# A change to a kernel

A Trainium2 kernel in raw Bass. Each change is traced through the code before it is run; then its result is given, and at the end why.

## The inputs

From the reference program:

~~~python
D_MODEL = 1024
BATCH = 1
SEQ = 128
DEPTH = 1
DEC_BATCH = 1
DEC_SEQ = 512
PAST_LEN = 128
GRID_W = 64
CONV_WIDTH = D_MODEL // 2
DN_HEADS = 4
DN_DK = (D_MODEL // 2) // DN_HEADS
DN_DV = (D_MODEL // 2) // DN_HEADS
DN_KEY = DN_HEADS * DN_DK
DN_VAL = DN_HEADS * DN_DV
CHUNK = 64
D_FF = 2816
N_MOD = 9
EPS = 1e-6
PROJ_DIM = 3 * CONV_WIDTH + 2 * DN_KEY + 2 * DN_VAL + 4 * DN_HEADS
SPLITS = [CONV_WIDTH, 2 * CONV_WIDTH, 3 * CONV_WIDTH,
          3 * CONV_WIDTH + 2 * DN_KEY + DN_VAL,
          3 * CONV_WIDTH + 2 * DN_KEY + 2 * DN_VAL]
kernel_name = "hybrid_conv_gdn_macaron_diffusion_step"
_drawn_inputs = setup_inputs
def setup_inputs(seed: int = 0) -> dict:
    key = jax.random.key(seed)
    ks = jax.random.split(key, 24)
    nrm = lambda k, shape, s: jax.random.normal(k, shape, jnp.float32) * s
    gain = lambda k, shape: 1.0 + 0.02 * jax.random.normal(k, shape, jnp.float32)
    dt = jnp.exp(jax.random.uniform(ks[15], (DEPTH, 2, DN_HEADS), jnp.float32,
                                    np.log(1e-3), np.log(1e-1)))
    return {
        "x_prompt": nrm(ks[0], (BATCH, SEQ, D_MODEL), 1.0),
        "x_sample": nrm(ks[1], (DEC_BATCH, DEC_SEQ, D_MODEL), 1.0),
        "state_dn_fwd": nrm(ks[2], (DEC_BATCH, DEPTH, DN_HEADS, DN_DK, DN_DV), 1.0),
        "state_dn_bwd": nrm(ks[3], (DEC_BATCH, DEPTH, DN_HEADS, DN_DK, DN_DV), 1.0),
        "c": nrm(ks[4], (DEC_BATCH, D_MODEL), 1.0),
        "c_ctx": nrm(ks[5], (D_MODEL,), 1.0),
        "w_ada": nrm(ks[6], (DEPTH, D_MODEL, N_MOD * D_MODEL), 0.5 * D_MODEL ** -0.5),
        "b_ada": nrm(ks[7], (DEPTH, N_MOD * D_MODEL), 0.02),
        "norm_ffn1": gain(ks[8], (DEPTH, D_MODEL)),
        "w_ffn1_in": nrm(ks[9], (DEPTH, D_MODEL, 2 * D_FF), D_MODEL ** -0.5),
        "w_ffn1_out": nrm(ks[10], (DEPTH, D_FF, D_MODEL), D_FF ** -0.5),
        "norm_mix": gain(ks[11], (DEPTH, D_MODEL)),
        "w_mix_in": nrm(ks[12], (DEPTH, D_MODEL, PROJ_DIM), D_MODEL ** -0.5),
        "conv_w": nrm(ks[13], (DEPTH, 3, CONV_WIDTH), 3 ** -0.5),
        "dn_conv_w": nrm(ks[14], (DEPTH, 3, 2 * DN_KEY + DN_VAL), 3 ** -0.5),
        "dn_a_log": jnp.log(jax.random.uniform(ks[16], (DEPTH, 2, DN_HEADS), jnp.float32, 1.0, 16.0)),
        "dn_dt_bias": dt + jnp.log(-jnp.expm1(-dt)),
        "dn_norm": gain(ks[17], (DEPTH, DN_DV)),
        "w_mix_out": nrm(ks[18], (DEPTH, CONV_WIDTH + DN_VAL, D_MODEL), (CONV_WIDTH + DN_VAL) ** -0.5),
        "norm_ffn2": gain(ks[19], (DEPTH, D_MODEL)),
        "w_ffn2_in": nrm(ks[20], (DEPTH, D_MODEL, 2 * D_FF), D_MODEL ** -0.5),
        "w_ffn2_out": nrm(ks[21], (DEPTH, D_FF, D_MODEL), D_FF ** -0.5),
        "norm_final": gain(ks[22], (D_MODEL,)),
    }
def setup_inputs(seed=0):
    import zlib
    import numpy as np
    out = dict(_drawn_inputs(seed))
    spreads = {}
    factors = {'state_dn_bwd': 2.887,
     'norm_ffn1': 8.0,
     'dn_norm': 64.0,
     'norm_ffn2': 21.738,
     'norm_final': 7.935}
    for name, (base, spread) in spreads.items():
        noise = np.random.default_rng([zlib.crc32(name.encode()), seed]).standard_normal(out[name].shape)
        drawn = base * np.exp(spread * noise) if base else spread * noise
        out[name] = __import__('jax').numpy.asarray(drawn.astype(out[name].dtype))
    for name, factor in factors.items():
        out[name] = (out[name] * factor).astype(out[name].dtype)
    return out
~~~

## The kernel

This version passes the check below. Parts that the changes do not touch are left out, as marked.

~~~python
from contextlib import ExitStack
import numpy as np
import concourse.bass as bass
from concourse import mybir
F32 = mybir.dt.float32
F32R = mybir.dt.float32r
BF16 = mybir.dt.bfloat16
ALU = mybir.AluOpType
ACT = mybir.ActivationFunctionType
P = 128
D = 1024
KD = D // P
# ... lines 13 to 24 left out
HEADS = 4
# ... lines 26 to 30 left out
BS = 16
# ... lines 32 to 34 left out
GROUPS_DN = 2 * NC
HPL = BPC * (BS * P + BS)
# ... lines 37 to 43 left out
U_MI = U_F1O + 3 * KD
U_MO = U_MI + 28
# ... lines 46 to 51 left out
A_MI = A_F1O + KD
A_MO = A_MI + 28
# ... lines 54 to 63 left out
def constants():
# ... lines 65 to 82 left out
    out[:, C_SUB:C_ROW] = (np.eye(BS) - np.triu(np.ones((BS, BS)), 1)).reshape(1, -1)
    return out
def hybrid_layer(nc, x_prompt, x_sample, state_f, state_b, c, c_ctx, w_ada, b_ada, norm1, w1i, w1o, norm_mix,
# ... lines 86 to 88 left out
    with ctx:
        sem = lambda name: ctx.enter_context(nc.semaphore(name))
        place = {"at": 16512}
        def sb(name, shape, dt, at=None):
            size = int(np.prod(shape[1:])) * (2 if dt == BF16 else 4)
            if at is None:
                at = place["at"]
                place["at"] += (size + 31) // 32 * 32
            return nc.alloc_sbuf_tensor_at(name, shape, dt, offset=at)
        x = sb("x", [P, KD, T], F32)
        at_h = place["at"]
        h_hi = sb("h_hi", [P, KD, T + 2], F32R)
# ... lines 101 to 106 stand in the diff
        at_wlo = place["at"]
        w_lo = sb("w_lo", [P, 2, KD * P], F32R)
        at_sa = place["at"]
# ... lines 110 to 112 left out
        at_ssq = place["at"]
# ... lines 114 to 124 left out
        ones_t = ones[:, 0:1].to_broadcast([P, P])
# ... lines 126 to 149 left out
        B = 4 * T
# ... lines 151 to 169 left out
        sel = sb("sel", [P, 2, 4, HEADS * BS], F32, at=at_g + 36 * B + 4096)
# ... lines 171 to 185 left out
        DT = per("DT")
        Erow, LTp, QKp, qgp = per("Erow"), per("LTp"), per("QKp"), per("qgp")
        spots = [at_g + 20 * B + 2048 * i for i in range(2)]
# ... lines 189 to 195 stand in the diff
        spots = [at_g + 40 * B + 2048 * i for i in range(4)] + [at_h + 2048 * i for i in range(18)] + \
                [at_g + 8 * B + 2048, at_g + 8 * B + 4096, at_g + 40 * B + 8192, at_g + 8 * B]
        one = lambda name: sb(name, [P, HEADS, P], F32, at=spots.pop(0))
# ... lines 199 to 208 left out
        W = per("W")
# ... lines 210 to 212 left out
        d_lt = nc.dram_tensor("d_lt", [(NC + 1) // 2, 2 * HEADS * HPL], F32).ap()
        d_qk, d_qg, d_ke = keep("d_qk", P * CW), keep("d_qg", P * CW), keep("d_ke", P * CW)
        d_sel = nc.dram_tensor("d_sel", [(NC + 1) // 2, 2 * 4 * P * HEADS * BS], F32).ap()
# ... lines 216 to 218 left out
        def view(t, dims):
            return bass.AP(tensor=t.tensor, offset=t.offset, ap=dims)
# ... lines 221 to 260 left out
        PART = (slice(0, TH), slice(TH, T))
        PARTW = (slice(0, TH), slice(TH, T + 2))
# ... lines 263 to 269 left out
        pk_in, solved = sem("pk_in"), sem("solved")
        in_s = in_x[3:5]
        w_in = [sem(f"w_in{s}") for s in range(2)]
        hi_ready, lo_ready, mm_done = sem("hi_ready"), sem("lo_ready"), sem("mm_done")
# ... lines 274 to 289 left out
        def seq(engine):
            count = [0]
            def link(instruction):
                count[0] += 1
                instruction.then_inc(dve_step, 1)
                engine.wait_ge(dve_step, count[0])
# ... lines 296 to 298 left out
        k_mm, u_read, kk_rdy = sem("k_mm"), sem("u_read"), sem("kk_rdy")
# ... lines 300 to 313 left out
        in_sel, st_sel, SEL_ST = pair("in_sel"), sem("st_sel"), 16 * 8
# ... lines 315 to 352 left out
            c0 = chunk(n, d)
            return d == 0 if c0 == 0 or chunk(n, 0) == chunk(n, 1) else n < (c0 if d else NC - c0)
# ... lines 355 to 361 stand in the diff
                        src[64 * d + m * odd:64 * d + m * odd + m, :, :])
            high = d if part == 2 else 1 - d
            return (view(d_sel[b, part * size + 2 * high * BS * BS:], [[BS * BS, 2], [4 * BS * BS, m // 2], [1, BS * BS]]),
                    src[64 * d + high:64 * d + 2 * m:2, :, :])
        block = ctx.enter_context(nc.Block())
        @block.sync
        def _(sp):
            for t in range(NC):
                src = x_prompt[0] if t == 0 else x_sample[0, (t - 1) * P:t * P, :]
                sp.dma_start(xin[:, t, :], src).then_inc(in_x[t], 16)
            def load_w(u, slot, src, kt, wait=True):
                if wait:
                    sp.wait_ge(lo_ready, u - 1)
                sp.dma_start(w_raw[:, slot, 0:kt * P].rearrange("p (k f) -> p k f", k=kt),
                             src).then_inc(w_in[slot], 16)
# ... lines 377 to 398 left out
            for u in range(2):
                load_w(u, u, w_in_v[0][:, :, u * FF:u * FF + P], KD, wait=False)
# ... lines 401 to 455 left out
            def prep_store(g):
# ... lines 457 to 464 left out
                sp.dma_start(view(d_qk[n, d], [[CW, P], [1, CW]]), QKp[d][:, :, :]).then_inc(st_qk[d], 16)
                if i > 0:
                    sp.wait_ge(qg_rdy[d], i)
# ... lines 468 to 481 stand in the diff
                for part in (0, 2) if b == 0 else range(4):
                    for d in range(2):
                        dst, src = solved_part(b, part, d)
                        sp.dma_start(dst, src).then_inc(st_sel, 16)
            def load_sel(n):
                if n > 1:
                    sp.wait_ge(*q_rdy(n - 2, 1))
                sp.wait_ge(st_sel, SEL_ST * (n // 2 + 1))
                for half in range(2):
                    sp.dma_start(sel[:, n % 2, 2 * half:2 * half + 2, :].rearrange("p a (h c) -> p (a h) c", c=BS),
                                 view(d_sel[n // 2, (2 * half * HEADS * chunks_of(n // 2) + n % 2) * P * BS:],
                                      [[BS, P], [chunks_of(n // 2) * P * BS, 2 * HEADS], [1, BS]])
# ... lines 494 to 499 left out
            for n in range(28):
                col = strip_col(n)
                load_w(U_MI + n, n % 2, w_mi_v[:, :, col:col + P], KD)
                if n == 1:
                    sp.wait_ge(mm_done, U_MI)
# ... lines 505 to 509 left out
                    sp.dma_start(sub["mask"][:, :, :], consts[:, C_SUB:C_SUB + BS * BS].rearrange(
                        "p (a b) -> p a b", a=BS)).then_inc(in_tri, 16)
                    sp.dma_start(gsm["adt"][:, 0:8], a_log.rearrange("a b h -> a (b h)").to_broadcast([P, 8])
                                 ).then_inc(in_tri, 16)
                    sp.dma_start(gsm["adt"][:, 8:16], dt_bias.rearrange("a b h -> a (b h)").to_broadcast([P, 8])
                                 ).then_inc(in_tri, 16)
                g = n - PREP0 - 4
                if 0 <= g < GROUPS_DN:
                    prep_store(g)
                if g == 5:
# ... lines 520 to 530 stand in the diff
                                 ).then_inc(in_lev, 16)
# ... lines 532 to 541 stand in the diff
                    sp.wait_ge(w_mm[d], n - 1)
                sp.wait_ge(st_qk[d], 16 * (3 * NC - 2))
                sp.dma_start(ke[d][:, :, :], view(d_ke[n, d], [[CW, P], [1, CW]])).then_inc(in_ke[d], 16)
            def load_o(n, d):
# ... lines 546 to 548 left out
                sp.dma_start(QK[d][:, :, :], view(d_qk[n, d], [[CW, P], [1, CW]])).then_inc(in_qk[d], 16)
                if n > 0:
                    sp.dma_start(qg[d][:, :, :], view(d_qg[n, d], [[CW, P], [1, CW]])).then_inc(in_qk[d], 16)
# ... lines 552 to 554 left out
            for d in range(2):
                load_ke(1, d)
            sp.wait_ge(tok_tr, 10)
# ... lines 558 to 565 stand in the diff
                load_o(n + 1, 0)
                if n + 2 < NC:
# ... lines 568 to 573 stand in the diff
                for b in range(2):
                    load_w(U_F2I + 2 * i + b, b, w_in_v[1][:, :, bass.ds(P * i + b * FF, P)], KD)
            sp.wait_ge(mm_done, U_F2I)
            load_pair(1, S0[1], 0, pair_cols(NP[1]))
            with sp.Fori(2, NP[1]) as i:
                for b in range(2):
                    load_w(U_F2I + 2 * i + b, b, w_in_v[1][:, :, bass.ds(P * i + b * FF, P)], KD)
            load_pairs(1)
            for b, (k0, k1) in enumerate(KO):
                load_w(U_F2O + 3 * KD + b, b % 2, w_out_v[1][:, k0:k1, P * (KD - 1):P * KD], k1 - k0)
# ... lines 584 to 589 left out
        def _(pe):
            def unit(u, slot, kt, hi, lo, a_slot, start=True, stop=True, k0=0, h_wait=None, wide=True,
                     between=lambda k: None):
                to, part = (accw, PARTW) if wide else (acc, PART)
                pe.wait_ge(lo_ready, u + 1)
# ... lines 595 to 606 left out
            def acc_wait(a_half, slot):
                if not (isinstance(a_half, int) and a_half == 0):
                    pe.wait_ge(acc_free[slot], a_half)
# ... lines 610 to 682 left out
            def first_pair():
# ... lines 684 to 689 left out
                for b in range(2):
                    pe.wait_ge(lo_ready, b + 1)
# ... lines 692 to 714 left out
            def swiglu_in(i, u0, a0, after=(lambda: None, lambda: None)):
                for b in range(2):
                    acc_wait(a0 // 2 + i, b)
# ... lines 718 to 737 left out
            def seven(f, s, q):
                X, Y, Z, W = xyzw[q]
# ... lines 740 to 742 left out
                if early:
                    acc_wait(A_OUT[f] // 2 - 2 + (1 if first else 2), 0)
# ... lines 745 to 751 left out
                if early:
                    acc_wait(A_OUT[f] // 2 - 2 + (1 if first else 2), 1)
# ... lines 754 to 786 left out
            def swiglu_out(u0, a0, g0, g_hi, g_lo, before=lambda j: None, after=lambda j: None, upto=KD):
                for j in range(upto):
                    s = j % 2
                    before(j)
                    acc_wait(a0 // 2 + j // 2, s)
# ... lines 792 to 890 left out
            def first_levels(k):
                if k == 2:
                    level_tr(0, 0)
                if k == 5:
                    acc_wait(A_MO // 2, 0)
                    turn_r(0, 0)
            acc_wait(A_MI // 2, 0)
            unit(U_MI, 0, KD, h_hi, h_lo, 0, h_wait=lambda k: (h_rdy, KD + k + 1))
            sum_squares(1)
            acc_wait(A_MI // 2, 1)
            unit(U_MI + 1, 1, KD, h_hi, h_lo, 1)
            spread(1)
            for n in range(2, 28):
                if n == 2:
                    unit(U_MI + n, 0, KD, h_hi, h_lo, 2)
                else:
                    acc_wait(A_MI // 2 + n // 2, n % 2)
# ... lines 908 to 1000 left out
            def o_spread(i):
# ... lines 1002 to 1008 left out
                for h in range(HEADS):
                    last = pe.transpose(hs(ps[4 + i % 3], h), rc[:, HEADS * i + h:HEADS * i + h + 1].to_broadcast([P, P]),
# ... lines 1011 to 1013 left out
            for n in range(-1, NC):
# ... lines 1015 to 1021 left out
                if n == NC - 1:
                    o_squares(0)
                    for d in range(2):
                        for half in range(2):
                            o_product(n, d, half)
# ... lines 1027 to 1033 stand in the diff
                    turn_r(nx, 0)
                    s_product(n, 1)
                    level_x(nx, 1)
                    o_product(n, 0, 0)
                if more:
# ... lines 1039 to 1043 left out
                        tokens(3)
                    turn_r(nx, 1)
                    if n >= 0:
# ... lines 1047 to 1052 stand in the diff
                    level_tr(nx, 2)
                    if n >= 0:
                        o_product(n, 1, 1)
                    if nx < NC - 1:
                        level_x(nx + 1, 0)
            def pair_tile(k, wait=None, units=(0, 1)):
# ... lines 1059 to 1061 left out
                for s in units:
                    wh, wl = (w[:, s, k * P:k * P + P] for w in (w_hi, w_lo))
                    for n, (w, m) in enumerate(((wh, hi), (wh, lo), (wl, hi))):
# ... lines 1065 to 1069 left out
            def mix_out(j):
                s = 2 if j == 2 else j % 2
                pe.wait_ge(lo_ready, U_MO + j + 1)
# ... lines 1073 to 1081 left out
            pe.wait_ge(lo_ready, U_MO + 2)
# ... lines 1083 to 1097 left out
            for j in range(2, KD):
                if j > 2:
                    acc_wait(A_MO // 2 + j // 2, j % 2)
                mix_out(j)
            acc_wait(A_F2I // 2, 0)
            unit(U_F2I, 0, KD, h_hi, h_lo, 0, h_wait=lambda k: (h_rdy, 2 * KD + k + 1))
            sum_squares(2)
            acc_wait(A_F2I // 2, 1)
            unit(U_F2I + 1, 1, KD, h_hi, h_lo, 1, between=lambda k: spread(2) if k == 3 else None)
            unit(U_F2I + 2, 0, KD, h_hi, h_lo, 2)
            acc_wait(A_F2I // 2 + 1, 1)
# ... lines 1109 to 1122 left out
            def part(u, slot, to, t0, t1, k0, k1, start, stop):
                pe.wait_ge(lo_ready, u + 1)
# ... lines 1125 to 1136 left out
            acc_wait(A_F2O // 2 + 3, 1)
# ... lines 1138 to 1140 left out
            acc_wait(A_F2O // 2 + 4, 0)
# ... lines 1142 to 1152 left out
        def _(act):
# ... lines 1154 to 1240 left out
            def part_hi(f, i, v, src):
                if i < 4:
                    act.wait_ge(*tsum(f, i))
                nc.scalar.activation(v[0][:, :, :], src, ACT.Copy).then_inc(vhi, 1)
# ... lines 1245 to 1259 left out
            def operand_hi(s, p, w, src):
                nc.scalar.activation(w[0][:, :], src, ACT.Copy).then_inc(oh_rdy, 1)
# ... lines 1262 to 1277 left out
            def seven(f, s, q, prep=True, before_c11=lambda: None):
                X, Y, Z, W = xyzw[q]
# ... lines 1280 to 1286 left out
                nc.scalar.activation(p1, X, ACT.Copy).then_inc(act_ev, 1)
# ... lines 1288 to 1299 left out
                nc.scalar.activation(c11, X, ACT.Silu).then_inc(act_ev, 1)
# ... lines 1301 to 1395 left out
            def tok(t):
                act.wait_ge(tok_tr, 2 * t + 1)
                if t == 0:
                    act.wait_ge(st_lt, 16 * NC)
                    for d in range(2):
                        act.wait_ge(st_qk[d], 16 * (3 * NC - 2))
                nc.scalar.activation(ktok[:, t, :], ps[4 if t < 2 else 1][:, :], ACT.Copy).then_inc(tok_evA, 1)
# ... lines 1403 to 1421 left out
            for n in range(28):
# ... lines 1423 to 1439 left out
                if n == 25:
                    act.wait_ge(solved, 1)
                    for part in (1, 3):
                        for d in range(2):
                            dst, src = solved_part(0, part, d)
                            act.dma_start(dst, src).then_inc(st_sel, 16)
# ... lines 1446 to 1507 left out
            def w_out(n):
                act.wait_ge(rc_rdy, 2 * n + 2)
                for d in range(2):
                    p0 = 64 * (1 - d)
                    if n > 0:
                        act.wait_ge(v_mm[d], n)
                    nc.scalar.activation(flat(W[d])[p0:p0 + 64], flat(rc_of(n, 1))[p0:p0 + 64], ACT.Copy).then_inc(wc_rdy, 1)
# ... lines 1515 to 1527 left out
            for n in range(-1, NC):
                nx = n + 1
                if n < NC - 1:
# ... lines 1531 to 1557 left out
                    if n == 3:
                        act.wait_ge(st_sel, 3 * SEL_ST)
# ... lines 1560 to 1576 left out
            act.wait_ge(w_in[0], 16 * ((U_MO + 2) // 2) + 16)
# ... lines 1578 to 1658 left out
        def _(dve):
            link = seq(dve)
            def split_lo(u, slot, kt):
                dve.wait_ge(hi_ready, u + 1)
                nc.vector.tensor_tensor(w_lo[:, slot, 0:kt * P], w_raw[:, slot, 0:kt * P],
                                        w_hi[:, slot, 0:kt * P].bitcast(F32), ALU.subtract).then_inc(lo_ready, 1)
# ... lines 1665 to 1674 left out
            def ada_cols(n, base, blocks):
# ... lines 1676 to 1678 left out
                for b in range(blocks):
                    src = adat[:, b * P:b * P + P].rearrange("p (g i) -> p g i", i=32)
# ... lines 1681 to 1692 left out
            def add_squares(m, k, t0=0, t1=T):
                dve.wait_ge(sq_rdy, NC + KD * (m - 1) + k + 1)
                src = (sa, pn)[k % 2][:, t0:t1]
                if k == 0:
                    nc.vector.tensor_copy(ssq[:, :], src).then_inc(ssq_rdy, 1)
                else:
                    dve.wait_ge(ssq_rdy, KD * (m - 1) + k)
                    nc.vector.tensor_tensor(ssq[:, t0:t1], ssq[:, t0:t1], src, ALU.add).then_inc(ssq_rdy, 1)
# ... lines 1701 to 1746 left out
            def normed(f, k):
                if k > 1:
                    dve.wait_ge(*hf_rdy(f, k - 2))
                nc.vector.tensor_tensor(xn[k % 2][:, :], x[:, k, :], rinv[:, 0:T], ALU.mult).then_inc(vsum, 1)
# ... lines 1751 to 1756 left out
            def unit_scaled(f, i, a_slot):
                dve.wait_ge(mm_done, U_IN[f] + i + 1)
                half = a_slot % 2
# ... lines 1760 to 1768 left out
            def part_lo(f, i, v, src):
                dve.wait_ge(*th_rdy(f, i))
                nc.vector.tensor_tensor(v[1][:, :, :], src, v[0][:, :, :].bitcast(F32), ALU.subtract).then_inc(vlo, 1)
            def sums_of(f, s, q, free):
# ... lines 1773 to 1776 left out
                nc.vector.tensor_tensor(S1[2][:, :], rb[:, 0:HW4], rb[:, HW4:], ALU.add).then_inc(sum_rdy, 1)
# ... lines 1778 to 1786 left out
            def operand_lo(s, p, w, src):
                dve.wait_ge(oh_rdy, 7 * s + (p + 1))
                nc.vector.tensor_tensor(w[1][:, :], src, w[0][:, :].bitcast(F32), ALU.subtract).then_inc(op_rdy, 1)
            def gate_pair(f, s):
# ... lines 1791 to 1795 left out
                nc.vector.tensor_tensor(dst, sa[:, 0:T], pn[:, 0:T], ALU.mult).then_inc(gp_rdy, 1)
            def seven(f, s, q, prep=True, before_c21=lambda: None):
                X, Y, Z, W = xyzw[q]
                raw = raw_of(f, s, q)
                first = isinstance(s, int) and s == S0[f]
                if not first:
                    dve.wait_ge(pr_done, 7 * s)
                    nc.vector.tensor_tensor(c12, u2, xyzw[1 - q][3], ALU.add).then_inc(dve_ev, 1)
# ... lines 1804 to 1813 left out
                nc.vector.tensor_tensor(u2, p1, Y, ALU.add).then_inc(dve_ev, 1)
# ... lines 1815 to 1819 left out
                nc.vector.tensor_tensor(u3, u2, Z, ALU.add).then_inc(dve_ev, 1)
# ... lines 1821 to 1826 left out
                nc.vector.tensor_tensor(c22, u3, W, ALU.add).then_inc(dve_ev, 1)
# ... lines 1828 to 1835 left out
                nc.vector.tensor_tensor(c21, u2, Z, ALU.add).then_inc(dve_ev, 1)
# ... lines 1837 to 1843 left out
            def strassen(f):
# ... lines 1845 to 1888 left out
                nc.vector.tensor_tensor(c12, u2, xyzw[1][3], ALU.add).then_inc(dve_ev, 1)
# ... lines 1890 to 1914 left out
            def column_sum(n):
# ... lines 1916 to 1918 left out
                for i in range(2):
# ... lines 1920 to 1923 left out
                    nc.vector.scalar_tensor_tensor(out=to[:, i, :], in0=raw_at(n)[:, :], scalar=silu_c[:, k, i:i + 1],
                                                   in1=to[:, i, :], op0=ALU.mult, op1=ALU.add).then_inc(ac_rdy, 1)
# ... lines 1926 to 1998 left out
            def gates_first():
# ... lines 2000 to 2010 left out
                for d in range(2):
                    nc.vector.tensor_scalar(G["t3"][:, d], ab4[:, 2 * d + 1], -1.0, None, ALU.mult).then_inc(ab_ev, 1)
# ... lines 2013 to 2036 left out
            def prepare(i, d):
# ... lines 2038 to 2050 left out
                nc.vector.tensor_tensor(flat(QKp[d]), ps[7][:, :], flat(DT[d]), ALU.mult).then_inc(qk_rdy[d], 1)
                if d == 1 and i % 2 == 0:
                    for e in range(2):
                        dve.wait_ge(lt_rdy[e], i + 1)
                    if i == 0:
                        nc.vector.tensor_tensor(flat(LTp[1]), flat(LTp[1]), flat(LTp[0]), ALU.add).then_inc(ls_rdy, 1)
                    else:
                        for e in range(2):
                            nc.vector.tensor_tensor(flat(LTp[e]), flat(LTp[e]), flat(LTp[3 - e]), ALU.add).then_inc(ls_rdy, 1)
            def sub_start(b):
                dve.wait_ge(pk_in, 64 * (b + 1))
                if b == 0:
                    dve.wait_ge(in_tri, TRI_IN)
                u, neg, mask = (sub[n] for n in ("u", "n", "mask"))
                xs = x_of[b]
                half = P // 2
                nc.vector.tensor_tensor(neg[0:half, :, :], u[0:half, :, :], mask[0:half, :, :], ALU.mult)
                nc.vector.tensor_tensor(neg[half:P, :, :], u[half:P, :, :].rearrange("p a b -> p b a"),
                                        mask[half:P, :, :], ALU.mult).then_inc(u_read, 1)
                link(nc.vector.tensor_scalar(xs[:, :, :], mask[:, :, :], 0.0, None, ALU.max))
            def sub_rows(j1, j0, b=0):
                neg, xs, tmp = sub["n"], x_of[b], sub["tmp"]
                for j in range(j1, j0 - 1, -1):
                    w = BS - 1 - j
                    link(nc.vector.tensor_tensor(
# ... lines 2076 to 2085 stand in the diff
                if t == 0:
                    dve.wait_ge(st_lt, 16 * NC)
                    for d in range(2):
                        dve.wait_ge(st_qk[d], 16 * (3 * NC - 2))
                nc.vector.tensor_copy(vtok[:, t, :], ps[5][:, :]).then_inc(tok_evB, 1)
            flat = lambda t: t[:, :, :].rearrange("p h j -> p (h j)")
            def update(n, m):
                dve.wait_ge(tr_mm, 3 * n + m + 1)
                for i, (dst, rdy) in enumerate(((re_of(n, m), re_rdy), (rc_of(n, m), rc_rdy))):
# ... lines 2095 to 2098 left out
                    nc.vector.scalar_tensor_tensor(out=flat(dst), in0=ps[7][:, :], scalar=rows[:, 2 * m + i:2 * m + i + 1],
                                                   in1=flat(dst), op0=ALU.mult, op1=ALU.add).then_inc(rdy, 1)
            def rows_add(n):
                dve.wait_ge(rc_rdy, 2 * n + 1)
                for i, dst in enumerate((re_of(n, 1), rc_of(n, 1))):
                    dve.wait_ge(eq_rdy, 2 * n + i + 1)
                    nc.vector.scalar_tensor_tensor(out=flat(dst), in0=flat(Rc[0]), scalar=rows[:, 3 - i:4 - i],
                                                   in1=flat(dst), op0=ALU.mult, op1=ALU.add).then_inc(e_rdy, 1)
            for n in range(28):
# ... lines 2108 to 2111 left out
                if n == 6:
                    dve.wait_ge(in_tri, TRI_IN)
                    nc.vector.tensor_copy(negb[:, :, :], negf[:, :, :])
                    link(nc.vector.tensor_copy(identb[:, :], ident[:, :]))
                if n == 9:
                    gates_first()
                if 0 <= n - PREP0 - 2 < GROUPS_DN:
# ... lines 2119 to 2121 left out
                if n == 8:
                    dve.wait_ge(ab_mm, 1)
                    for b in range(2):
                        last = nc.vector.tensor_tensor(abt[:, PARTW[b]], ps[4 + b][0:2 * NAB, 0:TH + 2 * b],
                                                       rinv[0:2 * NAB, PARTW[b]], ALU.mult)
                    link(last)
                    for g, t0, t1 in GROUPS:
                        last = nc.vector.tensor_scalar(abt[:, t0:t1], abt[:, t0:t1], abt[:, T + g:T + g + 1], None, ALU.add)
                    last.then_inc(ab_ev, 1)
                if 9 <= n <= PREP0:
                    for t in range(2 * (n - 9), min(2 * (n - 9) + 2, NC)):
                        kt = qkv[:, 4:8, t * P:t * P + P]
# ... lines 2134 to 2150 stand in the diff
                elif n <= 12:
                    dve.wait_ge(pb_rdy, n)
                elif n > Z_0:
# ... lines 2154 to 2159 left out
                if n == 0:
                    split_lo(U_MI + 3, 1, KD)
                elif 1 < n < 26:
                    split_lo(U_MI + n + 2, n % 2, KD)
# ... lines 2164 to 2167 left out
                elif n % 3 == 1:
# ... lines 2169 to 2176 left out
                    for w in (0, 2):
                        for t0, t1, far in ((0, TP, 1), (TP, T, GRID_W)):
                            o = slice(t0 + far, t1) if w == 0 else slice(t0, t1 - far)
                            i = slice(t0, t1 - far) if w == 0 else slice(t0 + far, t1)
                            ins = nc.vector.scalar_tensor_tensor(out=cv[:, o], in0=uu[:, i], scalar=tap[w],
                                                                 in1=cv[:, o], op0=ALU.mult, op1=ALU.add)
                        link(ins)
# ... lines 2184 to 2192 left out
                if n == 20:
                    sub_start(0)
                    sub_rows(BS - 2, 9)
                if n == 21:
                    sub_rows(8, 3)
                if n == 23:
# ... lines 2199 to 2212 stand in the diff
            def o_add(i):
                c0 = ODONE[i]
                dve.wait_ge(osq_rdy, i + 1)
                if i == 0:
                    dve.wait_ge(oq_rdy, HEADS)
                nc.vector.tensor_tensor(osq[i % 3][:, :, :], osq[i % 3][:, :, :], qkv[:, 0:4, c0 * P:c0 * P + P], ALU.add
                                        ).then_inc(oq_rdy, 1)
            def w_add(n):
                dve.wait_ge(tr_mm, 3 * n + 3)
                dve.wait_ge(re_rdy, 2 * n + 2)
                for d in range(2):
                    p0 = 64 * d
                    if n > 0:
                        dve.wait_ge(v_mm[d], n)
                    nc.vector.tensor_tensor(flat(W[d])[p0:p0 + 64], flat(re_of(n, 1))[p0:p0 + 64], ps[7][p0:p0 + 64, :], ALU.add
                                            ).then_inc(wa_rdy, 1)
            def new_v(n, d):
# ... lines 2230 to 2232 left out
                beta4 = G["beta"][:, d, chunk(n, d), :].rearrange("p (h a) -> p h a", a=1).to_broadcast([P, HEADS, P])
                nc.vector.tensor_tensor(VN[d][:, :, :], b3(bank[d][1]), beta4, ALU.mult).then_inc(vn_rdy[d], 1)
# ... lines 2235 to 2249 left out
            def o_out(n, d):
# ... lines 2251 to 2254 left out
                nc.vector.tensor_tensor(dst, dst, b3(bank[d][2]), ALU.add).then_inc(o_read[d], 1)
            dve.wait_ge(in_lev, LEV_IN)
            for n in range(-1, NC):
# ... lines 2258 to 2261 left out
                if n == NC - 1:
                    o_add(1)
                    split_lo(U_MO + 1, 1, KD)
                if more:
# ... lines 2266 to 2268 left out
                        for d in range(2):
                            new_state(n, d)
                    if n >= 0:
# ... lines 2272 to 2287 stand in the diff
                    o_add(2)
# ... lines 2289 to 2307 stand in the diff
                nc.vector.tensor_tensor(yo_lo[:, :, c0 * P:c0 * P + P], ot[:, :, c0 * P:c0 * P + P],
                                        yo_hi[:, :, c0 * P:c0 * P + P].bitcast(F32), ALU.subtract).then_inc(yl_rdy, 1)
            def o_scale(i):
# ... lines 2311 to 2315 left out
                nc.vector.tensor_tensor(oc, oc, b3(ps[4 + i % 3]), ALU.mult).then_inc(on_rdy, 1)
# ... lines 2317 to 2319 left out
            for i in range(EARLY, NC):
# ... lines 2321 to 2323 left out
                last = nc.vector.tensor_tensor(oc, oc, zs[:, :, c0 * P:c0 * P + P], ALU.mult)
            link(last)
            dve.wait_ge(hi_ready, U_MO + 3)
            nc.vector.tensor_tensor(w3_lo[:, :], w_raw[:, 0, :], w3_hi[:, :].bitcast(F32), ALU.subtract
                                    ).then_inc(lo_ready, 1)
# ... lines 2329 to 2384 left out
            def scale_row(i, t):
                dve.wait_ge(r_rdy, 7 + i)
                dve.wait_ge(y_ev, KD + 2 * i)
                nc.vector.tensor_scalar(yo[:, t, :], yo[:, t, :], rfin[:, t:t + 1], None, ALU.mult).then_inc(y_fin, 1)
# ... lines 2389 to 2404 left out
        def _(pool):
            G = gsm
            bc = lambda t, d, c0: t[:, d, c0, :].rearrange("p (h a) -> p h a", a=1).to_broadcast([P, HEADS, P])
            rep = lambda m: m.rearrange("p (a j) -> p a j", a=1).to_broadcast([P, HEADS, P])
            def decayed_qk(n, d):
# ... lines 2410 to 2413 left out
                    pool.wait_ge(st_qk[d], 16 * (3 * n - 2))
                nc.gpsimd.tensor_tensor(qgp[d][:, :, :], qkv[:, 0:4, c0 * P:c0 * P + P], Erow[d][:, :, :], ALU.mult)
                nc.gpsimd.tensor_tensor(kep[d][:, :, :], qkv[:, 4:8, c0 * P:c0 * P + P], Erow[d][:, :, :], ALU.mult
                                        ).then_inc(qg_rdy[d], 1)
            for g in range(2, GROUPS_DN):
                decayed_qk(*divmod(g, 2))
            pool.wait_ge(in_lev, LEV_IN)
            blk4 = blk[:, :].rearrange("p (a b c) -> p a b c", a=1, b=BPC).to_broadcast([P, HEADS, BPC, BS])
            def expand(dst, n, i):
                src = sel[:, n % 2, i, :].rearrange("p (h a c) -> p h a c", h=HEADS, a=1)
                return nc.gpsimd.tensor_tensor(dst[:, :, :].rearrange("p h (b c) -> p h b c", c=BS),
                                               src.to_broadcast([P, HEADS, BPC, BS]), blk4, ALU.mult)
            def mask(n, m):
# ... lines 2427 to 2431 left out
                nc.gpsimd.tensor_tensor(NT[i % 2][:, :, :], LT[:, :, :], rep(lev[:, m, :]), ALU.mult).then_inc(lev_rdy, 1)
            def keys(n):
# ... lines 2434 to 2438 left out
                for d in range(2):
# ... lines 2440 to 2442 left out
                    nc.gpsimd.tensor_tensor(kg[d][:, :, :], kt, bc(G["kgs"], d, chunk(n, d)), ALU.mult
                                            ).then_inc(kg_rdy[d], 1)
            for n in range(NC):
                if n == 0:
                    pool.wait_ge(ls_rdy, NC)
                    mask(0, 0)
# ... lines 2449 to 2451 left out
                expand(Tc0, n, 0).then_inc(lev_rdy, 1)
                if n > 0:
# ... lines 2454 to 2459 stand in the diff
                if n > 0:
                    pool.wait_ge(tt_mm, 2 * n - 1)
# ... lines 2462 to 2469 left out
                mask(n, 1)
                mask(n, 2)
# ... lines 2472 to 2478 left out
            for i in range(EARLY):
                oc = ot[:, :, ODONE[i] * P:ODONE[i] * P + P]
                pool.wait_ge(osq_rdy, i + 1)
                nc.gpsimd.tensor_tensor(oc, oc, zs[:, :, ODONE[i] * P:ODONE[i] * P + P], ALU.mult).then_inc(oz_rdy, 1)
# ... lines 2483 to 2502 left out
~~~

## The check

Each version is built for the chip and then run in the instruction-level simulator with its race detector on. The run must end, and the outputs must be finite and agree with the reference within bounds. A version can fail by a data race, a semaphore race, a deadlock, NaN or inf, wrong values, a read of memory that it has not written, or a refusal by the build. The simulator fills memory that was never written with NaN and refuses most reads of bytes that still belong to an earlier tile.

## Change 1, to the kernel above

~~~diff
--- before.py
+++ after.py
@@ -101,6 +101,7 @@
         h_lo = sb("h_lo", [P, KD, T + 2], F32R)
         at_g = place["at"]
         place["at"] += 2 * 4 * KF * T
+        at_wraw = place["at"]
         w_raw = sb("w_raw", [P, 2, KD * P], F32)
         at_whi = place["at"]
         w_hi = sb("w_hi", [P, 2, KD * P], F32R)
@@ -189,7 +190,11 @@
         kep = per("kep")
         sub = {name: sb("sub_" + name, [P, BS, BS], F32, at=at_g + 32 * B + 1024 * i)
                for i, name in enumerate(("u", "n", "x", "xt", "tmp", "mask"))}
-        x_of = (sub["x"], sb("sub_x1", [P, BS, BS], F32, at=at_ssq + 1024), sb("sub_x2", [P, BS, BS], F32, at=at_ssq))
+        xx = sb("sub_xx", [P, 2, BS, BS], F32, at=at_ssq)
+        neg2, tmp2 = (sb(n, [P, 2, BS, BS], F32, at=at_wraw + 2048 * i) for i, n in enumerate(("sub_n2", "sub_tmp2")))
+        u_of = (sub["u"], sub["u"], sb("sub_u2", [P, BS, BS], F32, at=at_g + 36 * B + 8192))
+        x_of = (sub["x"], xx[:, 0, :, :], xx[:, 1, :, :])
+        xt_of = (sub["xt"], sub["xt"], sub["u"])
         early = [at_g + 32 * B + 6144, at_g + 32 * B + 8192, at_g + 36 * B + 6144, at_g + 36 * B + 8192]
         Tc0, NTa, LT, Rc0 = (sb(n, [P, HEADS, P], F32, at=at) for n, at in zip(("Tc0", "NTa", "LT", "Rc0"), early))
         LTp += [sb(f"LTk{d}", [P, HEADS, P], F32, at=early[d]) for d in range(2)]
@@ -355,7 +360,7 @@
         ODONE, EARLY = (0, 3, 2, 4, 1), 3
         def solved_part(b, part, d):
             m, size = 16 * chunks_of(b), P * HEADS * BS * chunks_of(b)
-            src = x_of[b] if (part == 0) == (d == 1) else sub["xt"]
+            src = x_of[b] if (part == 0) == (d == 1) else xt_of[b]
             if part < 2:
                 odd = d if part == 0 else 1 - d
                 return (view(d_sel[b, part * size + odd * BS * BS:], [[2 * BS * BS, m], [1, BS * BS]]),
@@ -468,14 +473,14 @@
                     sp.dma_start(view(d_qg[n, d], [[CW, P], [1, CW]]), qgp[d][:, :, :]).then_inc(st_qk[d], 16)
                     sp.dma_start(view(d_ke[n, d], [[CW, P], [1, CW]]), kep[d][:, :, :]).then_inc(st_qk[d], 16)
             def pack(b):
-                if b > 0:
-                    sp.wait_ge(u_read, b)
+                if b == 1:
+                    sp.wait_ge(u_read, 1)
                 sp.wait_ge(st_lt, 16 * (3, NC, NC)[b])
                 m = 16 * chunks_of(b)
                 for d in range(2):
                     for odd in range(2):
                         p0 = 64 * d + m * odd
-                        sp.dma_start(sub["u"][p0:p0 + m, :, :], view(d_lt[b, odd * (BS * P + BS):], [
+                        sp.dma_start(u_of[b][p0:p0 + m, :, :], view(d_lt[b, odd * (BS * P + BS):], [
                             [2 * (BS * P + BS), m], [P, BS], [1, BS]])).then_inc(pk_in, 16)
             def unpack(b):
                 sp.wait_ge(solved, b + 1)
@@ -520,11 +525,11 @@
                     pack(0)
                 if g == 9:
                     pack(1)
+                    pack(2)
                 if n == 27:
                     unpack(0)
                     load_lt(0)
                     load_sel(0)
-                    pack(2)
                 if n == 18:
                     sp.wait_ge(qn_rdy, NC)
                     sp.dma_start(lev[:, :, :], consts[:, C_LEV:C_LEV + LEVELS * P].rearrange("p (a b) -> p a b", b=P)
@@ -532,10 +537,7 @@
                     sp.dma_start(blk[:, :], consts[:, C_BLK:C_BLK + P]).then_inc(in_lev, 16)
                     sp.dma_start(rows[:, :], consts[:, C_ROW:C_ROW + 8]).then_inc(in_lev, 16)
             w_mo_v = w_mo[0].rearrange("(k p) f -> p k f", p=P)
-            for j in range(2):
-                load_w(U_MO + j, j % 2, w_mo_v[:, :, P * j:P * j + P], KD)
             load_sel(1)
-            unpack(1)
             sp.wait_ge(mm_done, U_MO)
             def load_ke(n, d):
                 if n > 1:
@@ -558,8 +560,10 @@
             for d, state in enumerate((state_f, state_b)):
                 sp.dma_start(Sc[d][:, :, :], state[0, 0].rearrange("h k v -> k h v")).then_inc(in_s[d], 16)
             for n in range(NC - 1):
-                if n == 2:
-                    unpack(2)
+                if n == 0:
+                    unpack(1)
+                    for j in range(2):
+                        load_w(U_MO + j, j % 2, w_mo_v[:, :, P * j:P * j + P], KD)
                 if n + 2 < NC:
                     load_sel(n + 2)
                     load_lt(n + 2)
@@ -568,6 +572,8 @@
                     for d in range(2):
                         load_ke(n + 2, d)
                 load_o(n + 1, 1)
+                if n == 0:
+                    unpack(2)
             for j in range(2, KD):
                 load_w(U_MO + j, j % 2, w_mo_v[:, :, P * j:P * j + P], KD)
             with sp.Fori(0, 2) as i:
@@ -1027,7 +1033,6 @@
                     o_squares(1)
                 if n < 0:
                     tokens(2)
-                    acc_wait(A_MO // 2, 1)
                 elif more:
                     level_tr(nx, 0)
                     s_product(n, 0)
@@ -1047,6 +1052,7 @@
                         w_product(nx, 1, s_of(nx, 1))
                     else:
                         tokens(4)
+                        acc_wait(A_MO // 2, 1)
                     level_x(nx, 2)
                     if n >= 0:
                         o_product(n, 1, 0)
@@ -2076,10 +2082,28 @@
                         tmp[:, 0:w, 0:w], neg[:, j:j + 1, j + 1:BS].to_broadcast([P, w, w]),
                         xs[:, j + 1:BS, j + 1:BS].rearrange("p k i -> p i k"), ALU.mult))
                     link(nc.vector.tensor_reduce(xs[:, j, j + 1:BS], tmp[:, 0:w, 0:w], mybir.AxisListType.X, ALU.add))
+            def both_start():
+                dve.wait_ge(pk_in, 64 * 3)
+                mask, half = sub["mask"], P // 2
+                for i in range(2):
+                    u = u_of[i + 1]
+                    nc.vector.tensor_tensor(neg2[0:half, i, :, :], u[0:half, :, :], mask[0:half, :, :], ALU.mult)
+                    last = nc.vector.tensor_tensor(neg2[half:P, i, :, :], u[half:P, :, :].rearrange("p a b -> p b a"),
+                                                   mask[half:P, :, :], ALU.mult)
+                last.then_inc(u_read, 1)
+                nc.vector.tensor_scalar(xx[:, 0, :, :], mask[:, :, :], 0.0, None, ALU.max)
+                link(nc.vector.tensor_scalar(xx[:, 1, :, :], mask[:, :, :], 0.0, None, ALU.max))
+            def both_rows(j1, j0):
+                for j in range(j1, j0 - 1, -1):
+                    w = BS - 1 - j
+                    link(nc.vector.tensor_tensor(
+                        tmp2[:, :, 0:w, 0:w], neg2[:, :, j:j + 1, j + 1:BS].to_broadcast([P, 2, w, w]),
+                        xx[:, :, j + 1:BS, j + 1:BS].rearrange("p b k i -> p b i k"), ALU.mult))
+                    link(nc.vector.tensor_reduce(xx[:, :, j, j + 1:BS], tmp2[:, :, 0:w, 0:w], mybir.AxisListType.X, ALU.add))
             def sub_end(b=0):
-                if b > 0:
-                    dve.wait_ge(st_sel, b * SEL_ST)
-                nc.vector.tensor_copy(sub["xt"][:, :, :], x_of[b][:, :, :].rearrange("p a b -> p b a")
+                if b == 1:
+                    dve.wait_ge(st_sel, SEL_ST)
+                nc.vector.tensor_copy(xt_of[b][:, :, :], x_of[b][:, :, :].rearrange("p a b -> p b a")
                                       ).then_inc(solved, 1)
             def tok(t):
                 dve.wait_ge(tok_tr, 2 * t + 2)
@@ -2134,17 +2158,12 @@
                         dve.wait_ge(k_mm, t + 1)
                         nc.vector.tensor_tensor(kt, kt, ps[4 + t % 2][:, :].rearrange("p (h j) -> p h j", h=HEADS), ALU.mult
                                                 ).then_inc(qn_rdy, 1)
-                if n == 26:
-                    tok(0)
                 if n == 27:
                     dve.wait_ge(in_lev, LEV_IN)
                     update(0, 0)
                     tok(1)
-                    sub_rows(1, 0, 1)
-                    sub_end(1)
+                    both_rows(2, 2)
                     rows_add(0)
-                    sub_start(2)
-                    sub_rows(BS - 2, 11, 2)
                 dve.wait_ge(mm_done, U_MI + n + 1)
                 if n == 0:
                     dve.wait_ge(r_rdy, 4)
@@ -2199,14 +2218,13 @@
                     sub_rows(2, 0)
                     sub_end()
                 if n == 24:
-                    sub_start(1)
-                    sub_rows(BS - 2, 9, 1)
+                    both_start()
+                    both_rows(BS - 2, 9)
                 if n == 25:
-                    sub_rows(8, 4, 1)
+                    tok(0)
+                    both_rows(8, 5)
                 if n == 26:
-                    sub_rows(3, 2, 1)
-                if n == 27:
-                    sub_rows(10, 8, 2)
+                    both_rows(4, 3)
             bank = [[ps[4 * d + i] for i in range(4)] for d in range(2)]
             b3 = lambda t: t[:, :].rearrange("p (h j) -> p h j", h=HEADS)
             s_of = lambda n, d: {0: None, 1: Sc[d], 2: Sa[d], 3: Sc[d], 4: Sa[d]}[n]
@@ -2272,16 +2290,13 @@
                         rows_add(nx)
                     if n < 0:
                         tok(2)
-                        sub_rows(7, 7, 2)
                     update(nx, 1)
                     if n < 0:
                         tok(3)
-                        sub_rows(6, 6, 2)
+                        both_rows(1, 1)
                     else:
                         for d in range(2):
                             v_less(nx, d)
-                        if n < 2:
-                            sub_rows((4, 1)[n], (3, 1)[n], 2)
                 if n > 0 and not o_first(n, 0):
                     o_out(n, 0)
                 if n == NC - 1:
@@ -2289,19 +2304,16 @@
                 if more:
                     if n < 0:
                         tok(4)
+                        both_rows(0, 0)
                     w_add(nx)
                     if n < 0:
-                        sub_rows(5, 5, 2)
+                        sub_end(1)
+                        sub_end(2)
                     if n == 3:
                         split_lo(U_MO, 0, KD)
                         o_add(0)
                 if n > 0 and not o_first(n, 1):
                     o_out(n, 1)
-                if n == 0:
-                    sub_rows(2, 2, 2)
-                if n == 1:
-                    sub_rows(0, 0, 2)
-                    sub_end(2)
             def o_low(i):
                 c0 = ODONE[i]
                 dve.wait_ge(yh_rdy, 4 + i + 1)
@@ -2454,6 +2466,8 @@
                     mask(n, 0)
                 if n > 0:
                     pool.wait_ge(tr_mm, 3 * n - 2)
+                if n == 0:
+                    pool.wait_ge(u_read, 2)
                 expand(Rc0, n, 1).then_inc(lev_rdy, 1)
                 if n == 0:
                     pool.wait_ge(y_rdy, 4)
~~~

### Trace

1. The hunks, in order.
   - `at_wraw` records the base of `w_raw`.
   - `xx` (2048 bytes at `at_ssq`) replaces x1 and x2. `neg2` and `tmp2` go at `at_wraw`. `sub_u2` goes at `at_g + 36 * B + 8192`. `xt_of[2]` is `sub["u"]`.
   - `solved_part` takes `xt_of[b]`.
   - `pack` waits on `u_read` only for b = 1 and writes `u_of[b]`.
   - `pack(2)` moves from n == 27 to g == 9.
   - The `U_MO` loads of j = 0, 1 and `unpack(1)` move into trip n = 0 of the later sync loop, and `unpack(2)` moves to the end of that trip.
   - On PE, `acc_wait(A_MO // 2, 1)` moves behind `tokens(4)`.
   - DVE gains `both_start` and `both_rows`; `sub_end` waits only for b == 1; `tok(0)` moves to n == 25; the rows are redistributed.
   - Pool gains `wait_ge(u_read, 2)` before `expand(Rc0...)`.

2. Weight overlay. One slot of `w_raw` is 1024 x 4 = 4096 bytes; `neg2` and `tmp2` are 2048 each, so together they cover exactly slot 0. Does a weight still need it? The last mixer unit in slot 0 is `U_MI+26`. DVE reads it in `split_lo(U_MI + n + 2, n % 2, KD)` at n = 24, which stands earlier in that trip than `both_start`. That split waits `hi_ready`, so the conversion by ACT is done too. The next load of slot 0 is `U_MO`, now behind `unpack(1)`, which waits `solved` 2. `sub_end(1)` follows the linked `both_rows(0, 0)`. Closed on both sides.

3. Rows. `both_rows` runs 14..9, 8..5, 4..3, 2, 1, 0: every j once, descending. For j = 14, w = 1; for j = 0, w = 15. Operands have partition plus three free dimensions, all in SBUF. The reduce over the innermost axis gives [P, 2, w], matching `xx[:, :, j, j + 1:BS]`. Both instructions are linked. The values match the single-block solve.

4. Semaphore counts. Each `pack` issues 4 DMAs, 64 counts. `sub_start(0)` waits 64, and `pack(1)` waits for `u_read` 1, which comes after that wait. `both_start` waits 192, the full total of the three packs, so their mixed completions cannot satisfy it early. `u_read` reaches 1 at n = 20 and 2 at n = 24; the new Pool wait of 2 matches.

5. `st_sel`. `SEL_ST` = 128, one block's eight stores. `sub_end(1)` overwrites `sub["xt"]` after 128, so block 0 is stored. `sub_end(2)` writes `sub["u"]`, whose last reader is `both_start`, many linked instructions before. `load_sel(2)` waits 256 and is issued before `unpack(2)`, so no later store can fill it. `load_sel(4)`, issued at n = 2, needs 384, after `unpack(2)` at n = 0. Can the sync queue stall? `unpack(1)` needs DVE to finish trip -1, whose printed needs are `tok_tr` and `tr_mm`. The printed split of `U_MO` is at DVE trip 3. The ACT lines that convert `U_MO` are left out; nothing printed closes a cycle.

6. PE move. Slot 1's wait now follows `tokens(2)` to `tokens(4)` and `turn_r(nx, 1)`. Printed token banks are 1, 4 and 5. The banks used by the turn are left out, so no conflict follows. `tok(0)` moves from early in n = 26 to the end of n = 25; by then the evacuation and splits of n = 25 are issued, and only the rows of trip 25 are passed over.

7. Space of `sub_u2`. Its offset is that of `early[3]`, which is `Rc0`. Pool writes `Rc0` after `u_read` 2, which is attached to the last of the four reads by `both_start`, so that overwrite is ordered. The remaining question is who fills `sub_u2` before DVE reads it.

8. `pack(2)` by hand. T = 128 + 512 = 640, so NC = 5, and block 2 contains one chunk: `m = 16 * chunks_of(b)` = 16. The destinations `p0 = 64 * d + m * odd` give partitions 0-15, 16-31, 64-79 and 80-95. For blocks 0 and 1, m = 32 and all 128 partitions are filled. Thus `sub_u2` receives only partitions 0-31 and 64-95.

9. The reader. `both_start` takes `u[0:half, :, :]` with half = 64 and then `u[half:P, :, :]`, for i = 1 with u = `u_of[2]`. Partitions 32-63 and 96-127 are therefore read without a write under that name. Before the change, block 2 was packed into `sub["u"]`, whose remaining partitions held block 1's values, written under the same name. The new tensor removes that cover, and no memset or other DMA targets `sub_u2`.

10. Would the surplus lanes matter to values? `solved_part(2, ...)` stores only `64 * d` up to `64 * d + 32`, so results in the surplus lanes never leave. Each lane is separate on VectorE, so finite leftovers are harmless. The bytes lie inside the `at_g` region used earlier by the first feed-forward part, so they hold older contents of another tensor. The check refuses a read of bytes that still belong to an earlier tile, so the read itself is the fault. Whether the checker attributes ownership for hand-placed overlapping tensors is the uncertain part.

11. Weighing. Weight overlay, counts, row order and stores close on printed lines. The left-out bank and ACT lines carry some unproved risk. The one fault that the printed lines show is on every schedule: the full-partition read of `sub_u2` at n = 24 after a half-filled `pack(2)`. The forecast is a refused read there; if ownership is not tracked at this placement, the surplus lanes are unused and the version would probably pass.

Verdict before the run: it reads memory that it has not written, or goes out of bounds (chance of passing: 37 in 100).

### Result

The version failed with a data race.

~~~text
RaceCondition: Single-core race (core 0)
WRITE(sub_n2_140) without proper synchronization with prior op READ(w_raw_52) which is DVE instruction #874, but this WRITE is only synchronized with DVE instructions through #870.
Prior Instruction I-11338 : DVE TensorTensor wait:S[hi_ready]>=63 out=[dt.float32r@w_lo_54_set:[[2048, 128], [1, 1024]]] in=[dt.float32@w_raw_52_set:[[2048, 128], [1, 1024]], dt.float32@w_hi_53_set:[[2048, 128], [1, 1024]]] op=AluOpType.subtract  update:S[lo_ready]++1
Current Instruction I-11340 : DVE TensorTensor wait:S[pk_in]>=192 out=[dt.float32@sub_n2_140_set:[[512, 64], [1, 256]]] in=[dt.float32@sub_u_133_set:[[256, 64], [1, 256]], dt.float32@sub_mask_138_set:[[256, 64], [1, 256]]] op=AluOpType.mult 
~~~

## Trying a fix

The message pairs DVE's read of `w_raw` (#874, waiting `hi_ready` 63) with the first write of `sub_n2`, ordered only through #870. The read is `split_lo(U_MI + 26, 0, KD)` in trip 24, so `U_MI + 27` is 63. Change 1 lays `neg2` and `tmp2` over slot 0 and calls `both_start` without a wait on that split. Its wait of 192 on `pk_in` covers DMAs, and queue order alone proves no completion. The split increments `lo_ready`, so a wait for `U_MI + 27` before the first write covers both overlays. The same function reads partitions 32-63 and 96-127 of `sub_u2`, which `pack(2)` never fills. Those lanes of `neg2` must still be written, since `both_rows` reads them; block 1's `sub["u"]` supplies what they held before.

~~~diff
--- before.py
+++ after.py
@@ -2085,10 +2085,13 @@
             def both_start():
                 dve.wait_ge(pk_in, 64 * 3)
+                dve.wait_ge(lo_ready, U_MI + 27)
                 mask, half = sub["mask"], P // 2
                 for i in range(2):
-                    u = u_of[i + 1]
-                    nc.vector.tensor_tensor(neg2[0:half, i, :, :], u[0:half, :, :], mask[0:half, :, :], ALU.mult)
-                    last = nc.vector.tensor_tensor(neg2[half:P, i, :, :], u[half:P, :, :].rearrange("p a b -> p b a"),
-                                                   mask[half:P, :, :], ALU.mult)
+                    for p0 in range(0, P, 32):
+                        u = u_of[i + 1] if p0 % half == 0 else u_of[1]
+                        src = u[p0:p0 + 32, :, :]
+                        if p0 >= half:
+                            src = src.rearrange("p a b -> p b a")
+                        last = nc.vector.tensor_tensor(neg2[p0:p0 + 32, i, :, :], src, mask[p0:p0 + 32, :, :], ALU.mult)
                 last.then_inc(u_read, 1)
                 nc.vector.tensor_scalar(xx[:, 0, :, :], mask[:, :, :], 0.0, None, ALU.max)
~~~

The count 63 is reached by the split just issued, and later increments of `lo_ready` come from DVE after this wait, so it can neither stall nor race. Each input and output of the eight products starts in one quadrant, and block 2's surplus lanes become finite written values. Further risk lies in what the early stop hid: `sub_u2` over an unprinted tensor, the earlier write of `xx` over `ssq`, and the moved token and bank waits. Chance of passing: 66 in 100.

The patched version passed the check.

The run confirms that the patched order satisfies the race detector; the patched version was not run on a chip. The wait cures the reported race and keeps the overlay and the joint solve. The replacement reads of `sub_u2` were not tested alone, so the run does not prove them needed. They make eight products where four stood, and the i = 0 block is split without need. The forecast's "later increments of `lo_ready` come from DVE" holds for the printed increments and guesses at the left-out lines.

## Why change 1 failed

The rule that decides the case is that, under this checker, an earlier place on the same engine's queue does not order a write after a read between two compute instructions; the write needs an explicit drain, or a wait that covers the reader's completion, either directly or through a later compute instruction of that engine or a chain of waits. It comes from the failing run's message, and the code's own `link` waits show the same habit.

Before the change, the next writer of this slot was the `U_MO` load, which `load_w` guards with `sp.wait_ge(lo_ready, u - 1)`, that is U_MI + 27.

The Trainium skill's VectorE page measures stale data for a read after a write with no wait. Whether a chip goes wrong on this write after a read was not tried.

The trace in hindsight. Step 2 went wrong. It found the right pair, then accepted that the split "stands earlier in that trip than `both_start`" and wrote "Closed on both sides". Position on the queue was taken as completion, and `hi_ready` covers only ACT's conversion, not DVE's own read. Between the two instructions the printed lines show only the wait on `pk_in`, and the message confirms that no wait there covers the split, although `load_w` demands `lo_ready` before it overwrites the slot. The later side of that step, the `U_MO` load behind `solved`, holds. Step 5 lists the printed needs of DVE trip -1 too shortly: `sub_end(1)` also waits for `st_sel` and `w_add` for `re_rdy`. The failure does not turn on this.

Steps 8 and 9 count rightly that `pack(2)` fills 64 partitions of `sub_u2` while `both_start` reads all 128. The patched version reads only the filled ones and takes the rest from `sub["u"]`. Whether the checker would have refused the full read was not run: the race stopped the version at the first product with i = 0, before any read of `sub_u2`. Step 11 is also false where it says that the weight overlay closes on printed lines and that the read of `sub_u2` is the one fault they show: the overlay write is another, and it comes first.

To carry over. When a scratch tensor is laid over a buffer that an earlier instruction of the same engine still reads, find the wait or explicit drain that covers that reader's completion, directly, through a later compute instruction of that engine or through a chain; under this checker neither queue order nor a wait on a DMA or another engine's work that is not itself ordered after the reader supplies it.
